# A change to a kernel

A Trainium2 kernel in raw Bass. Each change is traced through the code before it is run; then its result is given, and at the end why.

## The inputs

From the reference program:

~~~python
D_MODEL = 1024
BATCH = 1
SEQ = 512
DEPTH = 2
HEAD_DIM = 64
ROPE_DIMS = HEAD_DIM // 4
ROPE_THETA = 500000.0
Q_BLOCK = 128
CONV_W = 3
CONV_WIDTH = 512
DIFF_HEADS = 4
DIFF_V_DIM = 2 * HEAD_DIM
NSA_HEADS = 8
NSA_GROUPS = 2
NSA_HPG = NSA_HEADS // NSA_GROUPS
CMP_BLOCK = 32
CMP_STRIDE = 16
SEL_BLOCK = 64
SEL_TOPK = 16
N_LOCAL_SEL = 2
WINDOW = 512
PHI_HIDDEN = 128
BRANCH_WIDTH = 512
N_BRANCHES = 3
D_FF = 2816
ALPHA = (2 * DEPTH) ** 0.25
BETA = (8 * DEPTH) ** -0.25
LN_EPS = 1e-5
NEG = -1e30
BIG = 1e30
COL_SIZES = (CONV_WIDTH, CONV_WIDTH, CONV_WIDTH,
             DIFF_HEADS * 2 * HEAD_DIM, DIFF_HEADS * 2 * HEAD_DIM, DIFF_HEADS * DIFF_V_DIM,
             NSA_HEADS * HEAD_DIM, 6 * NSA_GROUPS * HEAD_DIM, N_BRANCHES * NSA_HEADS,
             N_BRANCHES * D_MODEL)
D_IN = sum(COL_SIZES)
SPLIT_POINTS = tuple(int(c) for c in np.cumsum(COL_SIZES)[:-1])
GRID_W = 64
CTX_LEN = 256
EPS = 1e-6
NEG_2 = -1e30
FOURIER_WIDTH = D_MODEL // 2
NA_KH = 8
def setup_inputs(seed=0):
    out = dict(first_inputs(seed))
    for name, value in second_inputs(seed + 1).items():
        if name != "x":
            out[name + "_2"] = value
    return out
def setup_inputs(seed=0):
    import zlib
    import numpy as np
    out = dict(_drawn_inputs(seed))
    spreads = {}
    factors = {'diff_lambda': 6.265,
     'diff_subln': 8.0,
     'nsa_cmp_pos': 7.435,
     'ffn_conv_b': 5.475,
     'ada_b_2': 2.976,
     'norm1_g_2': 8.0,
     'norm2_g_2': 6.324,
     'ev_q_norm_2': 8.0,
     'ev_k_norm_2': 8.0,
     'ev_sink_2': 8.0,
     'od_q_norm_2': 8.0,
     'od_k_norm_2': 8.0,
     'od_rel_bias_2': 25.041}
    for name, (base, spread) in spreads.items():
        noise = np.random.default_rng([zlib.crc32(name.encode()), seed]).standard_normal(out[name].shape)
        drawn = base * np.exp(spread * noise) if base else spread * noise
        out[name] = __import__('jax').numpy.asarray(drawn.astype(out[name].dtype))
    for name, factor in factors.items():
        out[name] = (out[name] * factor).astype(out[name].dtype)
    return out
~~~

## The kernel

This version passes the check below. Parts that the changes do not touch are left out, as marked.

~~~python
import math
from contextlib import ExitStack
import numpy as np
import concourse.bass as bass
from concourse import mybir
F32 = mybir.dt.float32
F32R = mybir.dt.float32r
ALU = mybir.AluOpType
ACT = mybir.ActivationFunctionType
AX = mybir.AxisListType
P = 128
D = 1024
S = 512
# ... lines 14 to 32 left out
    def add(tag, width, fn):
        plan.append((tag, width, fn))
# ... lines 35 to 135 left out
def const_tables():
    f = np.float32
    p = np.arange(P)
    out = {}
    out["ident"] = np.eye(P, dtype=f)
    out["tri"] = np.concatenate([np.zeros((P, 3 * P), f), np.where(p[None, :] > p[:, None], f(NEG), f(0))], axis=1).astype(f)
    inv = (f(500000.0) ** (-np.arange(0, 16, 2, dtype=f) / f(16))).astype(f)
# ... lines 143 to 157 stand in the diff
    prev = np.where(p[None, :] >= p[:, None], f(0), f(NEG)).astype(f)
    after = np.where(p[None, :] <= p[:, None], f(0), f(NEG)).astype(f)
    zero = np.zeros((P, 3 * P), f)
    out["win"] = np.concatenate([zero, prev, after, zero], axis=1)
    out["ones"] = np.ones((P, P), f)
    inv2 = (f(10000.0) ** (-np.arange(16, dtype=f) / f(16))).astype(f)
    tt = np.arange(S)
    ar = ((tt // 64).astype(f)[:, None] * inv2[None, :]).astype(f).astype(np.float64)
# ... lines 166 to 172 stand in the diff
        k = np.arange(n)
        a = 2 * np.pi * ((k[:, None] * k[None, :]) % n) / n
        return np.cos(a), np.sin(a)
    cc, sc = dft(128)
    big.append(("fcs", np.concatenate([cc, sc], axis=1).astype(f)))
# ... lines 178 to 183 left out
    return one, two, big
# ... lines 185 to 199 left out
    return np.concatenate(out, axis=2)
def offsets(pairs):
    out, at = {}, 0
# ... lines 203 to 214 left out
def param_arrays(i):
    b = lambda v: np.broadcast_to(np.asarray(v).reshape(1, -1), (P, np.asarray(v).size))
    fm = lambda v: v.reshape(-1, P).T
# ... lines 218 to 243 left out
        self.free = []
class Ring:
# ... lines 246 to 248 left out
    def next(self):
        b = self.banks[self.n % len(self.banks)]
        self.n += 1
        return b
# ... lines 253 to 257 left out
class Lane:
    def __init__(self, sem):
        self.sem = sem
        self.after = {}
    def begin(self, eng):
        self.eng, self.n, self.seen = eng, 0, {}
    def wait_ge(self, sem, value):
        if value > self.seen.get(sem.name, 0):
            self.seen[sem.name] = value
            self.eng.wait_ge(sem, value)
    def inc(self):
        self.n += 1
        return self.sem, 1
    def own(self):
        return self.sem, self.n
BASE = 16512
M0 = 17800
def build(nc, wts, cst1, cst2, big, par, crow, lamb, xin, xT, ctxT, relb, out):
    plan = panel_plan()
    one, two, bigt = const_tables()
# ... lines 278 to 282 left out
    with ctx:
        def sem(name):
            return ctx.enter_context(nc.semaphore(name))
        def buf(name, shape, off, dt=F32):
            n = int(np.prod(shape[1:]))
            assert off + n <= 53200 and off % 8 == 0, (name, off, n)
            return nc.alloc_sbuf_tensor_at(name, shape, dt, offset=BASE + 4 * off).ap()
        ps = ctx.enter_context(nc.psum_tensor("ps", [P, 8, 512], F32))
        banks = [Bank(ps[:, b, :]) for b in range(8)]
        lanes = {e: Lane(sem("done_" + e)) for e in ("pe", "act", "dve", "pool")}
        order = []
        def add(kind, **fields):
            u = Rec(fields, kind=kind, id=len(order))
            order.append(u)
            return u
        def PE(u):
            return "pe", u.id
        def ACT_(u):
            return "act", u.id
        def DVE(u):
            return "dve", u.id
        def POOL(u):
            return "pool", u.id
        def now(*which):
            return [(e, len(order) - 1) for e in which or ("pe", "act", "dve", "pool")]
        def at(token, less=0):
            where, n = token
            if where in lanes:
                return lanes[where].sem, lanes[where].after.get(n, 0) - less
            return token
# ... lines 313 to 328 left out
        def K(name):
            a, w = coff1[name]
            return CT[:, a:a + w]
# ... lines 332 to 337 left out
        s_raw = [sem(f"s_raw{i}") for i in range(NRAW)]
        s_lt = [sem(f"s_lt{i}") for i in range(NLT)]
        s_ct, s_pt, s_out = sem("s_ct"), sem("s_pt"), sem("s_out")
        s_xk = [sem(f"s_x0{k}") for k in range(4)]
        s_xd = sem("s_xd")
        ident = K("ident")
        tab, prm = (s_ct, 16), (s_pt, 16)
        small, turns, light, lows = [], [], [], []
        tick = [0]
        hook = {"gen": None, "rate": 12}
        def later(queue, wait, fn):
            queue.append((tick[0] + wait, fn))
        def run_later(queue, n=1 << 20, force=False):
            while queue and n and (force or queue[0][0] <= tick[0]):
                queue.pop(0)[1]()
                n -= 1
# ... lines 354 to 387 left out
        st = {"at": 0, "split": 0, "got": 0}
        sent = {0: 0, 1: 0}
        ready = {}
        def pump(most=1 << 20):
            for kind in (0, 1):
                bufs, sems_, free = slots[kind]
                while sent[kind] < len(kinds[kind]) and free[sent[kind] % len(bufs)] is not None:
# ... lines 395 to 398 left out
                    add("load", dst=bufs[slot][:, :w], src=src, sem=sems_[slot], free=free[slot])
# ... lines 400 to 459 left out
        def split(src, h, l, came, free=()):
            return DVE(add("split", src=src, h=h, l=l, came=list(came), free=[t for t in free if t]))
        def evac(dst, src, came, func=None, scale=1.0, bias=0.0, free=()):
            return ACT_(add("evac", dst=dst, src=src, func=func or ACT.Copy, scale=scale, bias=bias, came=list(came), free=list(free)))
# ... lines 464 to 502 left out
        def turn_blocks(b, srcs, came):
            return PE(add("turn_blocks", b=b.ap, srcs=srcs, eye=ident, came=list(came), free=b.free + [tab]))
        stored = [None]
        def fence(*extra, stores=True):
            w = now() + ([stored[0]] if stored[0] and stores else []) + list(extra)
# ... lines 508 to 515 left out
        POOL(add("constants"))
# ... lines 517 to 523 left out
        for k in range(4):
            add("load", dst=X0[:, 2 * k:2 * k + 2, :], src=xT[2 * k * P:(2 * k + 2) * P, :].rearrange("(k p) t -> p k t", p=P),
                sem=s_xk[k], free=[])
        add("load", dst=CT[:, :], src=cst1, sem=s_ct, free=[])
        add("load", dst=PR[:, :], src=par, sem=s_pt, free=[])
        take_up(0)
        run_later(lows, force=True)
# ... lines 531 to 534 left out
        GR, AT = Ring(banks[0:3]), Ring(banks[5:7])
        FR = Ring(banks[0:7])
# ... lines 537 to 539 left out
        s_cb = sem("s_cb")
        add("load", dst=CB[:, :, :], src=crow.rearrange("p (n k) -> p n k", n=2), sem=s_cb, free=[])
        cb_t = evac(CB[:, :, :], CB[:, :, :], [(s_cb, 16)], ACT.Silu)
        def ada_panel(l, q):
            p = get(("ada", l, q), 1)
            for n in range(2):
                half = stat()
                for a in range(2):
# ... lines 548 to 553 left out
                    later(light, 0, one_)
        def mix(l):
# ... lines 556 to 558 left out
            MG = buf(f"mg{l}", [P, 8, S], z0 + 4096)
# ... lines 560 to 573 left out
            PTB = [buf(f"ptb{l}{i}", [P, 1024], z0 + 12552 + 1024 * i) for i in range(2)]
            OB = buf(f"ob{l}", [P, 4, P], z0 + 14600)
            GS = [buf(f"gs{l}{i}", [P, S], z0 + 15112 + 512 * i)[:, :] for i in range(2)]
            GG = buf(f"gg{l}", [P, S], z0 + 16136)[:, :]
            PBY = [buf(f"pby{l}{i}", [P, 1024], M0 + 1024 + 2048 * i) for i in range(2)]
# ... lines 579 to 603 stand in the diff
                    for m, r in enumerate(both_chunks(p, 8, XH, XL, TOK, GR, x_ks, (tag, h) == ("dq", 0))):
                        rope(r[0], dst[:, 2 * h + m, :], tag, scale=SCALE if tag in ("dq", "nq") else 1.0)
            def tm_tile(p, i, width, ring=GR):
                b = ring.next()
                for k in range(8):
# ... lines 609 to 615 left out
            for h in range(2):
                p = get((("dv", h), l), 8)
                for i in range(4):
                    b, t = tm_tile(p, i, 256)
                    dv_t = evac(DV[:, i, h * 256:h * 256 + 256], b.ap[:, 0:256], [t])
# ... lines 621 to 623 left out
            a = evac(LAM[:, 2:4], LAM[:, 0:2], [DVE(u)], ACT.Exp)
            lam_t = DVE(add("lam_end", lam=LAM, came=a, init=LAM_INIT[l]))
            KP = [MG[:, 2 + 2 * i:4 + 2 * i, :].rearrange("p a n -> p (a n)")[:, 0:992].rearrange("p (j g n) -> p j g n", j=16, g=2)
                  for i in range(2)]
            HG = MG[:, 6, 0:128]
            cc_t = [None]
            kp_t = [None, None]
            def kp_add(w_, src, came):
                b = GR.next()
                u = add("block_pos", b=b.ap, kp=KP[w_], src=src, pos=Q(("pos", l))[:, w_ * 16:w_ * 16 + 16], came=came, free=b.free)
                b.free = [DVE(u)]
                kp_t[w_] = DVE(u)
            def phi_panel(w_, half):
                b = banks[7]
                p = get((("phi", w_, half), l), 8)
                for j in range(8):
                    jj = half * 8 + j
                    def one_(j=j, jj=jj):
                        u = add("phi", out=b.ap[:, 0:2 * NCMP], w=p.v[:, j, :], x=KP[w_][:, jj, :, :].rearrange("p g n -> p (g n)"),
                                first=jj == 0, last=jj == 15, weights=p.w, kp=kp_t[w_], free=b.free if jj == 0 else [], end=j == 7)
                        if j == 7:
                            p.done(PE(u))
                            if half == 1:
                                second_layer(w_, b, PE(u))
                    later(small, 2 if half == 0 else 0, one_)
            def second_layer(w_, b, t):
                a = evac(HG[:, w_ * 64:w_ * 64 + 2 * NCMP], b.ap[:, 0:2 * NCMP], [t], ACT.Gelu)
                h_ = [HG[:, w_ * 64 + g * NCMP:w_ * 64 + g * NCMP + NCMP] for g in range(2)]
                if w_ == 0:
                    u = add("phi2", parts=[(b.ap[g * 64:g * 64 + 64, 0:NCMP], Q(("w2k", l)), h_[g]) for g in range(2)], came=a)
                    cc_t[0] = evac(KCP[:, 0:NCMP], b.ap[:, 0:NCMP], [PE(u)])
                else:
                    u = add("phi2", parts=[(b.ap[0:NCMP, 64 * g:64 * g + 64], h_[g], Q(("w2v", l))) for g in range(2)], came=a)
                    cc_t[0] = evac(VCP[0:NCMP, :], b.ap[0:NCMP, 0:P], [PE(u)])
# ... lines 658 to 660 left out
            SA = banks[3:5]
# ... lines 662 to 681 left out
            def turned(src, n, came):
# ... lines 683 to 685 left out
                for k0 in range(0, n, 4):
                    k1 = min(n, k0 + 4)
                    b = AT.next()
# ... lines 689 to 704 left out
            def diff_item(h, i):
# ... lines 706 to 713 left out
                def s3():
# ... lines 715 to 717 left out
                    rs = stat()
                    u = add("diff_out", b=b.ap[:, 0:P], p=PTB[j], v=DV[:, :, h * P:h * P + P], n=i + 1, came=z["t"], v_t=dv_t,
                            free=b.free, o=OB[:, i, :], o_free=of[0], ss=stat(), rr=stat(), rs=rs)
                    ptf[j] = [PE(u)]
                    b.free = [ACT_(u)]
                    def scale():
                        z["o"] = DVE(add("diff_scale", o=OB[:, i, :], rs=rs, by=1.0 - LAM_INIT[l], came=[POOL(u), ACT_(u)]))
                    later(turns, 3, scale)
                    if i == 3:
                        def turn():
                            b2 = AT.next()
                            t = turn_blocks(b2, [OB[:, k, :] for k in range(4)], [z["o"]])
                            of[0] = [t]
                            y_t["b"] = evac(YB[:, h, :], b2.ap, [t], scale=Q(("sub", l)))
                            b2.free = [y_t["b"]]
                        later(turns, 5, turn)
                return s1, weigh, s2, s3
            def cmp_item(c):
# ... lines 736 to 747 left out
                def s2():
# ... lines 749 to 751 left out
                    for g in range(2):
                        b = AT.next()
                        u = add("cmp_turn", b=b.ap, p=z["p"][:, g * 4 * NCMP:g * 4 * NCMP + 4 * NCMP], came=z["w"], free=b.free,
                                pt=PTB[j][0:NCMP, g * S:g * S + S], pt_free=free)
                        z["e"]["free"] = PE(u)
                        b.free = [ACT_(u)]
                        z["t"] += b.free
                def s3():
# ... lines 760 to 762 left out
                    ptf[j] = [PE(u)]
                return s1, weigh, s2, s3
            def nsa_item(c, i, src):
# ... lines 766 to 775 left out
                def s3():
# ... lines 777 to 780 left out
                    ptf[j] = [PE(u)]
                    if last:
                        y_t["c"] = evac(YC[:, c, :], OBK.ap, [PE(u)])
# ... lines 784 to 793 left out
            def diff_part():
                yield from pipeline([diff_item(h, i) for h in range(4) for i in range(4)])
                run_later(turns, force=True)
            def nsa_part():
                its = []
                for c in range(4):
                    its += [cmp_item(c)]
                    its += [nsa_item(c, i, src) for i in range(4) for src in range(2)]
                yield from pipeline(its)
# ... lines 803 to 808 stand in the diff
            rope(r[0], KC, "kc", lambda d: kp_add(0, KC, d))
            r, t = fm_chunk(p, 1, 8, XH, XL, TOK, GR, xw)
            vc_t = evac(VC, r[0].ap, [t])
            r[0].free = [vc_t]
            p.done(t)
# ... lines 814 to 816 left out
            r, t = fm_chunk(p, 0, 8, XH, XL, TOK, GR, xw)
            rope(r[0], KS[:, 0, :], "ks")
            r, t = fm_chunk(p, 1, 8, XH, XL, TOK, GR, xw)
            p.done(t)
            rope(r[0], KS[:, 1, :], "ks")
            phi_panel(0, 1)
            p = get(("vsw", l), 8)
            for i in range(4):
                b, t = tm_tile(p, i, 256)
                vs_t[0] = evac(VS[:, i, :, :].rearrange("p s n -> p (s n)"), b.ap[:, 0:256], [t])
                b.free = [vs_t[0]]
            p.done(t)
            phi_panel(1, 0)
            p = get(("ng", l), 8)
            for i in range(4):
                b, t = tm_tile(p, i, 24)
                b.free = [evac(NG[:, i, :], b.ap[:, 0:24], [t])]
# ... lines 834 to 840 stand in the diff
                    r, t = fm_chunk(p, m, 8, XH, XL, TOK, GR, xw)
                    ab_t = evac(MG[:, m, :], r[0].ap, [r[0].w], free=ab_free[m])
                    r[0].free = [ab_t]
                p.done(t)
                if cp == 0:
                    phi_panel(1, 1)
                for c in (2 * cp, 2 * cp + 1):
                    p = get((("acv", c), l), 8)
                    r, t = fm_chunk(p, 0, 8, XH, XL, TOK, GR, xw)
                    a = evac(GS[0], r[0].ap, [r[0].w], free=gs_free[0])
                    r[0].free = [a]
                    r, t = fm_chunk(p, 1, 8, XH, XL, TOK, GR, xw)
                    p.done(t)
                    b = r[0]
                    u = add("conv", v=b.ap, gs=GS[0], cv=GS[1], acc=GG, ab=MG[:, c % 2, :], taps=Q(("caw", l))[:, 3 * c:3 * c + 3],
                            came=b.w, gate=a, ab_t=ab_t)
                    u2 = add("conv_taps", cv=GS[1], acc=GG, ab=MG[:, c % 2, :], taps=Q(("caw", l))[:, 3 * c:3 * c + 3],
                             came=ACT_(u), ab_t=ab_t)
                    b.free = gs_free[0] = [DVE(u)]
                    ab_free[c % 2] = [DVE(u2)]
                    y_ks.append(split(GG, YH[:, c, :], YL[:, c, :], [DVE(u2)], [stored[0], *diff_end]))
                    if c == 0:
                        run_later(small, force=True)
                        finish_bg()
                        run_later(turns, force=True)
# ... lines 866 to 870 left out
            gs_free = [gs_free[0], ab_free[1]]
            MH, ML = buf(f"mh{l}", [P, 8, S], M0 + 18432, F32R), buf(f"ml{l}", [P, 8, S], M0 + 22528, F32R)
            def branch(br, y_ks, mw=None):
                for mp in range(4):
                    pg, s_ = get((("mg", br, mp), l), 8), []
                    for m in range(2):
                        r, t = fm_chunk(pg, m, 8, XH, XL, TOK, GR, xw)
                        s_.append(evac(GS[m], r[0].ap, [t], ACT.Sigmoid, free=gs_free[m]))
# ... lines 879 to 881 left out
                    for m in range(2):
                        r, t = fm_chunk(pb_, m, 4, YH, YL, TOK, GR, [], y_ks)
                        mo = MG[:, 2 * mp + m, :]
                        u = add("gate", first=br == 0, m=mo, g=GS[m], y=r[0].ap, came=[s_[m], t])
                        r[0].free = gs_free[m] = [DVE(u)]
# ... lines 887 to 901 left out
        def load_x(l, which, where, xres):
            XT = buf(f"xt{l}{which}", [P, 4, D], where)
            s_res = sem(f"s_res{l}{which}")
            add("load", dst=XT[:, :, :], src=xres.rearrange("(i p) n -> p i n", p=P), sem=s_res,
                free=now() + ([stored[0]] if stored[0] else []))
            return XT, (s_res, 16)
        nxd = [0]
        def layer_norm(l, which, tag, act_of, a_ks, xres, pieces, xkeep, piece_done=None):
# ... lines 910 to 912 left out
            run_later(turns, force=True)
# ... lines 914 to 977 left out
            if not last2:
                pg, pb_ = get((("lng", which), l), 1), get((("lnb", which), l), 1)
                for i in range(4):
                    def gain(i=i):
                        u = add("ln_gain", x=XT[:, i, :], g=pg.v[:, 0, :], b=pb_.v[:, 0, :], g_t=pg.w, b_t=pb_.w, came=turned_t[7])
                        if i == 3:
                            pg.done(DVE(u))
                            pb_.done(DVE(u))
                            add("load", dst=xkeep.rearrange("(i p) n -> p i n", p=P), src=XT[:, :, :], sem=s_xd, free=[DVE(u)])
# ... lines 987 to 1012 left out
        s_ct2, s_big, s_xc = sem("s_ct2"), sem("s_big"), sem("s_xc")
# ... lines 1014 to 1016 left out
        SA = buf("sa", [P, 768], M0 + 32768)
        SQ = [buf("sq0", [P, 768], M0 + 34336), buf("sq1", [P, 768], M0 + 33536)]
# ... lines 1019 to 1024 left out
        def square(mc, j, came):
            a, b = span[j]
            dst = SA if mc == 0 else SQ[mc % 2]
# ... lines 1028 to 1047 left out
        def early_tables(free):
            add("load", dst=CT2[:, P:], src=cst2[:, P:], sem=s_ct2, free=free)
        def early_piece(k1, t):
# ... lines 1051 to 1053 left out
            if k1 == 14:
                add("load", dst=XC[:, :, :], src=ctxT.rearrange("(k p) t -> p k t", p=P), sem=s_xc, free=[t])
# ... lines 1056 to 1064 left out
        def second():
            nonlocal tab
            tab, bigw = (s_ct2, 16), (s_big, 16)
            add("load", dst=BT[:, :], src=big, sem=s_big, free=now("pe", "act", "dve"))
            FR = Ring(banks[0:6])
# ... lines 1070 to 1148 left out
            def ffn2(l, ns):
# ... lines 1150 to 1156 left out
                for part, (j0, j1) in enumerate(PARTS):
# ... lines 1158 to 1172 left out
                    for m in range(8 if part < 2 else 7):
# ... lines 1174 to 1176 left out
                        if part == 2 and l == 1:
                            add("load", dst=out[ms[0] * P:ms[-1] * P + P, :].rearrange("(k p) t -> p k t", p=P),
                                src=XX[:, ms[0]:ms[-1] + 1, :], sem=s_out, free=list(xr_t))
            U = [buf(f"u{i}", [P, 256], M0 + 33536 + 256 * i) for i in range(3)]
            UQ = [buf(f"uq{i}", [P, 256], M0 + 34336 + 256 * i) for i in range(2)]
            class Heads:
# ... lines 1183 to 1204 left out
                def scale(self, x):
                    b, nh, w_, tile = x.b, x.nh, x.nh * 64, x.tile
                    u = add("head_scale", u=U[x.n % 3][:, 0:w_], q=UQ[x.n % 2][:, 0:w_], b=b.ap[:, 0:w_], nh=nh,
                            rs=x.rs.rearrange("p (h o) -> p h o", o=1).to_broadcast([P, nh, 64]), came=x.rt,
# ... lines 1209 to 1211 left out
                            sin=K2("r2")[:, tile * 64 + 32:tile * 64 + 64] if x.rope else None, tab=tab)
# ... lines 1213 to 1215 left out
                def turn(self, x):
                    u, b2 = U[x.n % 3], FR.next()
                    t = turn_blocks(b2, [u[:, y * P:y * P + P] for y in range(x.nh // 2)], [x.d])
                    self.u_free[x.n % 3] = [t]
                    b2.free = [x.place(b2, t)]
# ... lines 1221 to 1239 left out
            def attend(pairs, PB, PTB, sets, turn_banks, stages=((0, 0), (1, 1), (4, 5), (2, 3), (3, 4))):
# ... lines 1241 to 1243 left out
                def pair(n, it):
# ... lines 1245 to 1266 left out
                    def s2():
                        z["t"] = []
                        free = ptf[jt]
                        for k0 in range(0, 2 * nk, 4):
# ... lines 1271 to 1273 left out
                            dst, src = PTB[jt][:, k0 * P:k1 * P], b.ap[:, 0:(k1 - k0) * P]
# ... lines 1275 to 1303 left out
            def even():
# ... lines 1305 to 1371 left out
                PTB = [buf(f"ept{i}", [P, 1280], M0 + (6912, 32768)[i]) for i in range(2)]
# ... lines 1373 to 1415 left out
            def odd():
# ... lines 1417 to 1419 left out
                VX = buf("ovx", [P, 4, D], M0 + 4096)
                VC = buf("ovc", [P, 2, D], M0 + 12288)
                hd, last_t = Heads(), {}
                for q in range(12):
# ... lines 1424 to 1426 left out
                    run_later(turns, force=True)
                    for i in range(n):
# ... lines 1429 to 1431 left out
                        if q >= 8:
                            if hd.row:
                                hd.end()
                            dst = (VX[:, i, :] if i < 4 else VC[:, i - 4, :])[:, (q - 8) * 256:(q - 8) * 256 + 256]
                            v_t = evac(dst, b.ap[:, 0:256], [t])
                            b.free = [v_t]
                            continue
                        def place_(b2, t2, i=i, q=q):
                            src = b2.ap[:, 0:256].rearrange("p (a n) -> p a n", a=2)
# ... lines 1441 to 1446 left out
                            for T_, c0, n0, a0, a1, gain in at_:
                                last_t["q"] = evac(T_[:, c0:c0 + 2, n0:n0 + a1 - a0], src[:, :, a0:a1], [t2], scale=gain)
# ... lines 1449 to 1451 left out
                OH = buf("oh", [P, 8, S], M0, F32R)
                OL = buf("ol", [P, 8, S], M0 + 18432, F32R)
                E = buf("oe", [P, 13, 256], M0 + 14336)
                PB = [buf(f"opb{i}", [P, 1024], M0 + 22528 + 1024 * i) for i in range(4)]
# ... lines 1456 to 1462 stand in the diff
                for h in range(4):
                    load_bias(h)
                o_ks, pairs = [None] * 8, []
                for c in range(8):
                    for i in range(4):
# ... lines 1468 to 1470 left out
                        def plus(c=c, i=i):
                            v = [3 * ((2 * c + g) % 4) + (0, 1, 1, 2)[i] for g in range(2)]
                            return [E[:, a::12 - a, :] for a in v]
# ... lines 1474 to 1482 left out
                        pairs.append(dict(
                            w=512, q=[QT[pp, c, i * P:i * P + P] for pp in halves], k=keys, plus=plus,
                            plus_t=[zero_t] + [(s_e[h % 4], 16 * (h // 4 + 1)) for h in (2 * c, 2 * c + 1)], scored=scored, least=[3e38] * 2, sink=None, came=[last_t["q"]],
# ... lines 1486 to 1510 left out
        def pe_program(T, pe):
            def matmul(*a, **kw):
                return T.matmul(*a, skip_group_check=True, **kw)
            for u in order:
                kind = u.kind
                if kind == "dense":
# ... lines 1517 to 1522 left out
                    T.matmul(u.out, u.sh, u.mh, start=u.first, stop=False)
                    T.matmul(u.out, u.sh, u.ml, start=False, stop=False)
                    i = T.matmul(u.out, u.sl, u.mh, start=False, stop=u.last)
                    if u.end:
                        i.then_inc(*pe.inc())
                elif kind == "turn_blocks":
                    for t in u.came + u.free:
                        pe.wait_ge(*at(t))
# ... lines 1531 to 1542 stand in the diff
                    for t in u.free:
                        pe.wait_ge(*at(t))
                    for g in range(2):
                        own, other = slice(g * 64, g * 64 + 64), slice(64 - g * 64, 128 - g * 64)
                        i = T.matmul(u.b[other, :], K("ident")[own, own], u.src[own, :], start=True, stop=True)
# ... lines 1548 to 1556 left out
                elif kind == "phi2":
                    pe.wait_ge(*prm)
                    pe.wait_ge(*at(u.came))
                    for o_, s, m in u.parts:
                        i = T.matmul(o_, s, m, start=True, stop=True)
                    i.then_inc(*pe.inc())
                elif kind == "diff_out":
# ... lines 1564 to 1568 left out
                    for k in range(u.n):
                        i = T.matmul(u.b, u.p[:, k * P:k * P + P], u.v[:, k, :], start=k == 0, stop=k == u.n - 1)
                    i.then_inc(*pe.inc())
                elif kind == "cmp_scores":
                    for t in u.came + u.free:
                        pe.wait_ge(*at(t))
                    for o_, q, k in u.parts:
                        i = T.matmul(o_, q, k, start=True, stop=True)
                    i.then_inc(*pe.inc())
                elif kind == "cmp_turn":
# ... lines 1579 to 1581 left out
                    for i in range(4):
                        m = T.transpose(u.b[0:NCMP, i * P:i * P + P], u.p[:, i * NCMP:i * NCMP + NCMP], K("ident"))
# ... lines 1584 to 1598 left out
                elif kind == "ln_turn":
# ... lines 1600 to 1602 left out
                    i = T.transpose(u.out, u.x, u.eye)
# ... lines 1604 to 1621 left out
                elif kind == "spread":
# ... lines 1623 to 1626 left out
                    T.matmul(u.out, u.ones, u.d, start=True, stop=True).then_inc(*pe.inc())
                elif kind == "dft_channels":
                    for t in u.came + u.free:
                        pe.wait_ge(*at(t))
                    T.matmul(u.out, u.x, u.f, start=True, stop=True).then_inc(*pe.inc())
# ... lines 1632 to 1638 left out
                elif kind == "pair_scores":
                    for t in u.came + u.free:
                        pe.wait_ge(*at(t))
                    for n, group in enumerate(u.groups):
                        if n:
                            pe.wait_ge(*pe.own())
                        for o_, q, k in group:
                            i = T.matmul(o_, q, k, start=True, stop=True)
# ... lines 1647 to 1655 left out
        def act_program(A, act):
            for u in order:
                kind = u.kind
                if kind == "weight_hi":
                    act.wait_ge(*u.came)
# ... lines 1661 to 1666 stand in the diff
                    act.wait_ge(*act.own())
                    A.activation(u.h, u.src, ACT.Copy).then_inc(*act.inc())
                elif kind == "evac":
                    for t in u.came + u.free:
                        act.wait_ge(*at(t))
                    act.wait_ge(*act.own())
                    if u.func == ACT.Copy and u.scale == 1.0:
                        A.activation(u.dst, u.src, ACT.Copy).then_inc(*act.inc())
                    else:
                        act.wait_ge(*prm)
                        A.activation(u.dst, u.src, u.func, scale=u.scale).then_inc(*act.inc())
                elif kind == "fence":
# ... lines 1679 to 1681 left out
                    A.activation(ST[:, 250:251], ST[:, 250:251], ACT.Copy).then_inc(*act.inc())
                elif kind == "diff_out":
                    act.wait_ge(*at(PE(u)))
# ... lines 1685 to 1687 left out
                    A.activation(u.o, u.b, ACT.Square, accum_out=u.ss).then_inc(*act.inc())
                    act.wait_ge(*act.own())
                    A.activation(u.o, u.b, ACT.Copy).then_inc(*act.inc())
                elif kind == "cmp_scores":
                    act.wait_ge(*at(DVE(u)))
                    act.wait_ge(*act.own())
                    A.activation(u.p, u.p, ACT.Exp).then_inc(*act.inc())
                elif kind == "cmp_turn":
                    act.wait_ge(*at(PE(u)))
# ... lines 1697 to 1699 left out
                    A.activation(u.pt, u.b[0:NCMP, :], ACT.Copy).then_inc(*act.inc())
                elif kind == "conv":
# ... lines 1702 to 1704 left out
                    A.activation(u.acc, u.cv, ACT.Copy, scale=u.taps[:, 2:3]).then_inc(*act.inc())
                elif kind == "ln_scale":
                    act.wait_ge(*at(POOL(u)))
                    for half in range(2):
                        x = u.x[:, half * 512:half * 512 + 512]
                        act.wait_ge(*act.own())
                        A.activation(x, x, ACT.Identity, bias=u.rs[:, 14:15], scale=u.rs[:, 15:16]).then_inc(*act.inc())
                elif kind == "ln_last":
# ... lines 1713 to 1715 left out
                    A.activation(u.x, u.b, ACT.Identity, bias=u.bias, scale=u.scale).then_inc(*act.inc())
                elif kind == "ln_split":
# ... lines 1718 to 1722 left out
                    A.activation(u.t, u.b, ACT.Identity, bias=u.bias, scale=u.scale).then_inc(*act.inc())
                    act.wait_ge(*act.own())
                    A.activation(u.h, u.b, ACT.Identity, bias=u.bias, scale=u.scale).then_inc(*act.inc())
                elif kind == "ln_halves":
                    act.wait_ge(*at(u.came))
                    act.wait_ge(*act.own())
                    A.activation(u.h, u.t, ACT.Copy).then_inc(*act.inc())
                elif kind == "up_conv":
# ... lines 1731 to 1734 left out
                    A.activation(u.h, u.b, ACT.Identity, bias=u.bias, scale=u.taps[:, 2:3]).then_inc(*act.inc())
                elif kind == "glu":
                    act.wait_ge(*at(u.came))
                    act.wait_ge(*act.own())
                    A.activation(u.a, u.a, ACT.Gelu).then_inc(*act.inc())
                elif kind == "squares":
# ... lines 1741 to 1744 left out
                    A.activation(u.q, u.x, ACT.Square).then_inc(*act.inc())
                elif kind == "norm_hi":
                    act.wait_ge(*at(u.came))
                    act.wait_ge(*act.own())
                    A.activation(u.h, u.t, ACT.Identity, bias=u.shift).then_inc(*act.inc())
                elif kind == "head_squares":
# ... lines 1751 to 1754 left out
                    A.activation(u.q, u.b, ACT.Square).then_inc(*act.inc())
                elif kind == "pair_scores":
                    for g in range(2):
                        act.wait_ge(*at(DVE(u), 1 - g))
                        act.wait_ge(*act.own())
                        A.activation(u.p[g], u.p[g], ACT.Exp, bias=u.nb[:, g:g + 1], scale=-1.0,
                                     accum_out=u.sum[:, g:g + 1]).then_inc(*act.inc())
                        if u.sink:
                            act.wait_ge(*prm)
                            act.wait_ge(*act.own())
                            A.activation(u.es[:, g:g + 1], u.sink[g], ACT.Exp, bias=u.nb[:, g:g + 1]).then_inc(*act.inc())
                act.after[u.id] = act.n
        def dve_program(V, dve):
            def tt(o_, a, b, op):
                dve.wait_ge(*dve.own())
                V.tensor_tensor(o_, a, b, op).then_inc(*dve.inc())
# ... lines 1771 to 1785 left out
            for u in order:
# ... lines 1787 to 1801 left out
                    dve.wait_ge(*dve.own())
                    V.memset(ST[:, 251:252], 0.0).then_inc(*dve.inc())
                elif kind == "ada_row":
                    dve.wait_ge(*u.came)
                    dve.wait_ge(*at(u.cs))
# ... lines 1807 to 1819 stand in the diff
                    total(u.lam[:, 0:2], u.sc.rearrange("p (a n) -> p a n", a=2))
                elif kind == "lam_end":
                    dve.wait_ge(*at(u.came))
                    tt(u.lam[:, 4:5], u.lam[:, 2:3], u.lam[:, 3:4], ALU.subtract)
                    ts(u.lam[:, 5:6], u.lam[:, 4:5], -1.0, -u.init, ALU.mult, ALU.add)
                elif kind == "block_pos":
                    dve.wait_ge(*at(u.came))
                    dve.wait_ge(*prm)
                    dve.wait_ge(*at(PE(u)))
# ... lines 1829 to 1842 left out
                elif kind == "diff_scale":
                    for t in u.came:
                        dve.wait_ge(*at(t))
                    ts(u.o, u.o, u.rs, u.by, ALU.mult, ALU.mult)
                elif kind == "cmp_scores":
                    dve.wait_ge(*at(PE(u)))
                    dve.wait_ge(*tab0)
# ... lines 1850 to 1853 left out
                    tt(both, u.s, K("cneg").rearrange("p (o n) -> p o n", o=1).to_broadcast([P, 2, 4 * NCMP]), ALU.add)
                    top(u.max, each)
                    tt(each, each, u.max.rearrange("p (i o) -> p i o", o=1).to_broadcast([P, 8, NCMP]), ALU.subtract)
                elif kind == "cmp_weights":
# ... lines 1858 to 1864 left out
                    stt(both, K("cneg").rearrange("p (o n) -> p o n", o=1).to_broadcast([P, 2, 4 * NCMP]), -0.5, both,
# ... lines 1866 to 1898 left out
                elif kind == "ln_scale":
                    dve.wait_ge(*dve.own())
                    V.bn_aggr(u.rs[:, 12:14], u.rs[:, 0:12]).then_inc(*dve.inc())
                    ts(u.rs[:, 14:15], u.rs[:, 13:14], 1.0, 1e-5, ALU.mult, ALU.add)
                    ts(u.rs[:, 12:13], u.rs[:, 12:13], -1.0, None, ALU.mult)
# ... lines 1904 to 1959 left out
                elif kind == "head_scale":
# ... lines 1961 to 1964 left out
                    tt(h3(u.u), h3(u.b), u.rs, ALU.mult)
                    if u.g is not None:
                        tt(h3(u.u), h3(u.u), u.g, ALU.mult)
                    if u.rope:
# ... lines 1969 to 1971 left out
                        cb, sb = (x.rearrange("p (o a n) -> p o a n", o=1, a=2).to_broadcast([P, u.nh, 2, 16]) for x in (u.cos, u.sin))
# ... lines 1973 to 1982 left out
                elif kind == "pair_scores":
                    dve.wait_ge(*at(PE(u)))
# ... lines 1985 to 2000 left out
                elif kind == "evac_dve":
# ... lines 2002 to 2005 left out
                    V.tensor_copy(u.dst, u.src).then_inc(*dve.inc())
                dve.after[u.id] = dve.n
        def pool_program(G, pool):
            def tt(o_, a, b, op):
                pool.wait_ge(*pool.own())
                G.tensor_tensor(o_, a, b, op).then_inc(*pool.inc())
# ... lines 2012 to 2016 left out
            for u in order:
# ... lines 2018 to 2023 left out
                    G.memset(ONE, 1.0).then_inc(*pool.inc())
                elif kind == "fence":
                    for t in u.all:
                        pool.wait_ge(*at(t))
# ... lines 2028 to 2033 stand in the diff
                elif kind == "diff_out":
                    pool.wait_ge(*at(ACT_(u)))
                    ts(u.rr, u.ss, 1.0 / P, 1e-5, ALU.mult, ALU.add)
                    inv_sqrt(u.rs, u.rr)
                elif kind == "ln_scale":
                    pool.wait_ge(*at(DVE(u), 1))
                    inv_sqrt(u.rs[:, 15:16], u.rs[:, 14:15])
                    pool.wait_ge(*at(DVE(u)))
                    tt(u.rs[:, 14:15], u.rs[:, 12:13], u.rs[:, 15:16], ALU.mult)
# ... lines 2043 to 2046 left out
                elif kind == "rms_root":
                    pool.wait_ge(*at(DVE(u)))
                    inv_sqrt(u.rs, u.rr)
                elif kind == "head_squares":
                    pool.wait_ge(*at(DVE(u)))
                    ts(u.rr, u.ss, u.by, u.eps, ALU.mult, ALU.add)
                    inv_sqrt(u.rs, u.rr)
                pool.after[u.id] = pool.n
        def sp_program(Y, sp):
            for u in order:
                if u.kind == "load":
                    for t in u.free:
                        sp.wait_ge(*at(t))
                    Y.dma_start(u.dst, u.src).then_inc(u.sem, 16)
            sp.wait_ge(s_xd, 16 * nxd[0])
            sp.wait_ge(s_out, 16 * 7)
        tab0 = (s_ct, 16)
# ... lines 2064 to 2089 left out
def host_arrays(i):
    one, two, big = const_tables()
# ... lines 2092 to 2098 left out
    return dict(
        wts=np.concatenate(panels), cst1=c(np.concatenate([v for _, v in one], axis=1)),
# ... lines 2101 to 2103 left out
        lamb=c(np.broadcast_to(i["diff_lambda"][:, [0, 2, 1, 3]].reshape(DEPTH, 1, 256), (DEPTH, P, 256))), xin=c(i["x"][0]), xT=c(i["x"][0].T), ctxT=c(i["ctx_2"][0].T), relb=c(rb))
def kernel(**inputs):
# ... lines 2106 to 2113 left out
    return np.ascontiguousarray(np.asarray(r.results[0]["out_0"]).T).reshape(1, S, D)
~~~

## The check

Each version is built for the chip and then run in the instruction-level simulator with its race detector on. The run must end, and the outputs must be finite and agree with the reference within bounds. A version can fail by a data race, a semaphore race, a deadlock, NaN or inf, wrong values, a read of memory that it has not written, or a refusal by the build. The simulator fills memory that was never written with NaN and refuses most reads of bytes that still belong to an earlier tile.

## Change 1, to the kernel above

~~~diff
--- before.py
+++ after.py
@@ -143,15 +143,13 @@
     ang = (np.arange(S, dtype=f)[:, None] * inv[None, :]).astype(f)
     cos = np.cos(ang.astype(np.float64)).astype(f)
     sin = np.sin(ang.astype(np.float64)).astype(f)
-    ct, st, rot = np.ones((P, S), f), np.zeros((P, S), f), np.zeros((P, P), f)
+    ct, st = np.ones((P, S), f), np.zeros((P, S), f)
     for h in range(2):
         for d in range(8):
             a, b = h * 64 + d, h * 64 + 8 + d
             ct[a], ct[b] = cos[:, d], cos[:, d]
-            st[a], st[b] = sin[:, d], sin[:, d]
-            rot[b, a] = -1.0
-            rot[a, b] = 1.0
-    out["rc"], out["rs"], out["rot"] = ct, st, rot
+            st[a], st[b] = -sin[:, d], sin[:, d]
+    out["rc"], out["rs"] = ct, st
     t = np.arange(S).reshape(4, P).T
     ok = (np.arange(NCMP) * 16 + 31)[None, None, :] <= t[:, :, None]
     out["cneg"] = np.where(ok, f(0), f(NEG)).astype(f).reshape(P, -1)
@@ -166,7 +164,7 @@
     ac = ((tt % 64).astype(f)[:, None] * inv2[None, :]).astype(f).astype(np.float64)
     e = np.concatenate([np.cos(ar), np.cos(ac), np.sin(ar), np.sin(ac)], axis=1).astype(f)
     out["r2"] = e.reshape(4, P, 64).transpose(1, 0, 2).reshape(P, -1)
-    one = [(k, out[k]) for k in ("ident", "tri", "rc", "rs", "rot", "cneg")]
+    one = [(k, out[k]) for k in ("ident", "tri", "rc", "rs", "cneg")]
     two = [(k, out[k]) for k in ("ident", "ones", "win", "r2")]
     big = []
     def dft(n):
@@ -579,25 +577,32 @@
             PBV = buf(f"pbv{l}", [P, 2048], z0 + 4096)
             junk[0] = MG[:, 7, :]
             fw = fence(stores=False)
-            tmp, t1 = GS
             xw = [x_ready]
             s_lam = sem(f"s_lam{l}")
             LB = PB[:, 0:256]
             add("load", dst=LB, src=lamb[l], sem=s_lam, free=fw)
             rt = {}
-            tmp_free = [[]]
+            s_sw = [sem(f"s_sw{l}{j}") for j in range(2)]
+            Y0 = buf(f"y0{l}", [P, S], M0)[:, :]
+            swapped = [GG, MG[:, 2, :]]
+            z = POOL(add("zeros", bufs=swapped, came=fw))
+            tmp_free, sw_free, ropes = [[], []], [[z], [z]], [0]
             def rope(b, dst, key, then=None, scale=1.0):
                 run_later(turns, force=True)
-                a = evac(tmp, b.ap, [b.w], scale=scale, free=tmp_free[0])
+                j, sw = ropes[0] % 2, swapped[ropes[0] % 2]
+                ropes[0] += 1
+                came = s_sw[j], 64 * ((ropes[0] + 1) // 2)
+                a = evac(GS[j], b.ap, [b.w], scale=scale, free=tmp_free[j])
                 b.free = [a]
-                def turn():
-                    b2 = GR.next()
-                    u = add("rope", b=b2.ap, tmp=tmp, t1=t1, dst=dst, came=a, free=b2.free)
-                    b2.free = tmp_free[0] = [DVE(u)]
+                add("rope_swap", src=GS[j], dst=sw, sem=s_sw[j], came=a, free=sw_free[j])
+                add("rope_own", tmp=GS[j], dst=dst, came=a)
+                def other():
+                    u = add("rope_other", sw=sw, dst=dst, came=came)
+                    tmp_free[j] = sw_free[j] = [DVE(u)]
                     rt[key] = DVE(u)
                     if then:
                         then(DVE(u))
-                later(turns, 3, turn)
+                later(turns, 6, other)
             def rope_chunks(tag, dst):
                 for h in range(2):
                     p = get(((tag, h), l), 8)
@@ -803,6 +808,9 @@
             held[:] = [Rec(a=2048, n=2048, free=stored[0])] if stored[0] else []
             hook["gen"], hook["rate"] = diff_part(), 5
             rope_chunks("nq", NQ)
+            run_later(turns, force=True)
+            swapped[1] = Y0
+            sw_free[1] = [POOL(add("zeros", bufs=[Y0], came=[stored[0]] if stored[0] else []))]
             KC, VC = MG[:, 0, :], MG[:, 1, :]
             p = get(("kvc", l), 8)
             r, t = fm_chunk(p, 0, 8, XH, XL, TOK, GR, xw)
@@ -834,7 +842,7 @@
             p.done(t)
             ng_t[0] = evac(NG[:, :, :], NG[:, :, :], b.free, ACT.Sigmoid)
             y_ks, diff_end = [], []
-            ab_free, gs_free = [kp_t, kp_t], [tmp_free[0], tmp_free[0]]
+            ab_free, gs_free = [kp_t, kp_t], [tmp_free[0], tmp_free[1]]
             for cp in range(2):
                 p = get((("ab", cp), l), 8)
                 for m in range(2):
@@ -1456,7 +1464,7 @@
                 PTB = [buf(f"opt{i}", [P, 1024], M0 + 32768 + 1024 * i) for i in range(2)]
                 s_e = [sem(f"s_e{i}") for i in range(4)]
                 e_free = [w] * 4
-                zero_t = POOL(add("zeros", bufs=(E[:, 12, :],)))
+                zero_t = POOL(add("zeros", bufs=(E[:, 12, :],), came=[]))
                 def load_bias(h):
                     e_ = E[:, 3 * (h % 4):3 * (h % 4) + 3, :].rearrange("p v n -> p (v n)")
                     add("load", dst=e_, src=relb[h], sem=s_e[h % 4], free=e_free[h % 4])
@@ -1531,12 +1539,6 @@
                     for j, s in enumerate(u.srcs):
                         i = T.transpose(u.b[:, j * P:j * P + P], s, u.eye)
                     i.then_inc(*pe.inc())
-                elif kind == "rope":
-                    pe.wait_ge(*at(u.came))
-                    pe.wait_ge(*tab0)
-                    for t in u.free:
-                        pe.wait_ge(*at(t))
-                    T.matmul(u.b, K("rot"), u.tmp, start=True, stop=True).then_inc(*pe.inc())
                 elif kind == "block_pos":
                     pe.wait_ge(*at(u.came))
                     pe.wait_ge(*tab0)
@@ -1661,6 +1663,12 @@
                     for t in u.free:
                         act.wait_ge(*at(t))
                     A.activation(u.h, u.raw, ACT.Copy).then_inc(*act.inc())
+                elif kind == "rope_swap":
+                    act.wait_ge(*at(u.came))
+                    for t in u.free:
+                        act.wait_ge(*at(t))
+                    for a, b in ((0, 8), (8, 0), (64, 72), (72, 64)):
+                        A.dma_start(u.dst[a:a + 8, :], u.src[b:b + 8, :]).then_inc(u.sem, 16)
                 elif kind == "split":
                     for t in u.came + u.free:
                         act.wait_ge(*at(t))
@@ -1807,13 +1815,14 @@
                     dve.wait_ge(*prm)
                     dve.wait_ge(*dve.own())
                     V.tensor_tensor_reduce(u.junk, u.w, u.c, 1.0, u.to, ALU.mult, ALU.add, u.sum).then_inc(*dve.inc())
-                elif kind == "rope":
+                elif kind == "rope_own":
                     dve.wait_ge(*at(u.came))
                     dve.wait_ge(*tab0)
-                    tt(u.t1, u.tmp, K("rc"), ALU.mult)
-                    dve.wait_ge(*at(PE(u)))
-                    tt(u.tmp, u.b, K("rs"), ALU.mult)
-                    tt(u.dst, u.t1, u.tmp, ALU.add)
+                    tt(u.dst, u.tmp, K("rc"), ALU.mult)
+                elif kind == "rope_other":
+                    dve.wait_ge(*u.came)
+                    tt(u.sw, u.sw, K("rs"), ALU.mult)
+                    tt(u.dst, u.dst, u.sw, ALU.add)
                 elif kind == "lam_dots":
                     dve.wait_ge(*u.came)
                     tt(u.sc, u.lb[:, 0:128], u.lb[:, 128:256], ALU.mult)
@@ -2028,6 +2037,8 @@
                     pool.wait_ge(*pool.own())
                     G.memset(ST[:, 252:253], 0.0).then_inc(*pool.inc())
                 elif kind == "zeros":
+                    for t in u.came:
+                        pool.wait_ge(*at(t))
                     for z in u.bufs:
                         pool.wait_ge(*pool.own())
                         G.memset(z[tuple([slice(None)] * len(z.shape))], 0.0).then_inc(*pool.inc())
~~~

### Trace

1. Hunks in order.
- `const_tables`: `rot` is dropped and the sign moves into `st`. `one` loses 128 columns.
- `mix` head: `tmp`/`t1` become `GS[j]`. New are `s_sw[0..1]`, `Y0` ([P,512] at M0) and `swapped = [GG, MG[:, 2, :]]`, with a `zeros` on Pool.
- `rope`: a PE matmul becomes `rope_swap` (4 ACT DMAs), `rope_own` and `rope_other` (DVE). The delay goes from 3 to 6.
- After `nq`: `swapped[1] = Y0`, zeroed by Pool.
- `gs_free` takes both `tmp_free` entries.
- `odd`: `zeros` gets `came=[]`.
- PE loses `rope`, ACT gains `rope_swap`, DVE gains two kinds, and the Pool `zeros` gains waits.

2. Does the arithmetic agree? The old matmul gives row a = `rot[b, a]` * tmp[b] = -tmp[b], and row b = +tmp[a], each times +sin. The new copy puts src rows 8..15 in dst 0..7 and src 0..7 in 8..15, likewise 64/72. Then `st[a]` = -sin and `st[b]` = +sin multiply them. Row 3 is -x[11] sin and row 11 is +x[3] sin, both as before. The pairs (0,8),(8,0),(64,72),(72,64) cover all d for both h. Equal.

3. What of the other 96 rows of `sw`? They are multiplied by st = 0, so they must be finite. `zeros` writes all 128 rows of GG and MG[:, 2, :] before use, and later in-place products keep 0*0 = 0. `Y0` is zeroed too. No NaN arises unless something else writes these buffers meanwhile.

4. Table space: `one` shrinks. `offsets` and the loaded arrays derive from the same list, and the only `K("rot")` printed goes away with the PE branch. Lines left out might name it; none printed does.

5. Semaphore counts. Each swap adds 4 x 16 = 64. Rope 0: j=0, `ropes`=1, value 64*(2//2)=64. Rope 1: j=1, 64*(3//2)=64. Rope 2: j=0, 128. Rope 11: j=1, 64*(13//2)=384, its sixth use. Ropes 12, 13, 14 are kc, ks, ks: j=0 with 448, j=1 with 448, j=0 with 512. Every wait equals the full total for its use number. The Trainium skill (DMA: Bandwidth & Descriptors) warns that in-flight DMAs sharing a semaphore can meet a partial threshold. Here the wait is for the sum of all four, so a partial count cannot reach it.

6. Can the next round's increments come before the previous wait? `rope` begins with `run_later(turns, force=True)`, so the previous `other` is always in `order` and `tmp_free[j]` is set. The ACT `evac` into `GS[j]` waits for DVE `rope_other` of the same j, which came after its `wait_ge`. The following `rope_swap` sits behind it on ACT. For rope 13, `sw_free[1]` is a Pool token and no longer names the DVE, but `tmp_free[1]` was not reset and still carries rope 11's `rope_other`. Ordered.

7. Reading `GS[j]`: `rope_swap` waits `at(u.came)`, the completion of the evac, before issuing; being on the same queue would not be enough. `rope_own` waits for the same token. The next overwrite of `GS[j]` waits for `rope_other`, behind `wait_ge(*u.came)` and behind `rope_own` through `dve.own()`. Both readers are covered.

8. Writing `sw`: the DMA waits `sw_free[j]`: first the Pool zero token, then DVE `rope_other`. The DVE reads the zero rows after the DMA semaphore, and that DMA was issued after ACT waited for Pool, so the zero writes are ordered by chain. The first `zeros` waits `fw`, already used as an iterable in `free=fw`.

9. Removed waits. The old DVE code waited `PE(u)` before writing `dst`, and PE also waited `b2.free`. Now `rope_own` writes `dst` after the evac only. The evac waits `b.w`, the end of the projection on PE. The destinations are filled after `fence`; KC = MG[:, 0, :] has no printed earlier use in the layer. `rope_other` has no `tab0` wait, but its `rope_own` did on the same queue. The new code takes no bank in the turn, and `b.free = [a]` still guards the source bank.

10. MG[:, 2, :] is also the start of `KP[0]`. `block_pos` writes it after kc. Before that, `run_later(turns, force=True)` and `swapped[1] = Y0` retire it, and its last user, rope 11's `rope_other`, is on DVE like `block_pos`. If `PBV` at z0+4096 covered it too, KC, VC and KP would already occupy those words in that phase while `diff_part` runs, so diff items using PBV would have clashed before. `junk` is MG[:, 7, :], disjoint.

11. `Y0` is M0..M0+512. `PBY` begins at M0+1024 and M0+3072: disjoint. Its zeros wait for `stored[0]`, the pending store; the split into YH waits for the same token. Placements of YH, YL, YB are left out. If YH[:, 0, :] is on those words, its writer waits `DVE(u2)`, later on DVE than every `rope_other`. A YB there would matter since `diff_part` writes it; the printed lines do not place it.

12. GG: `conv` writes it from ACT after DVE work that follows the last `rope_other`. GS[0] is guarded by `gs_free`, read after the last ks turn, for the vsw and ng panels lie between. GS[1] is a conv buffer, touched after that turn.

13. Could delay 6 leave `kp_t[0]` None when `phi` runs (delay 2)? The VC chunk of 8 k-steps lies between the kc rope and the panel. Where `tick` advances is left out; if per k-step, the turn fires within that chunk. If per chunk it would be late, but a hook rate of 12 or 5 suggests fine ticks. The `dk` turns have the whole `dv` phase before `diff_part` starts.

14. Legality: the copies are SBUF to SBUF, fp32, issued from ACT, with no cast; 8-partition rows at any start are DMA territory. The DVE operands are full 128-partition tiles starting in quadrant 0. The Pool memset touches SBUF only. Four more semaphores over two layers is small growth.

15. Deadlock: `rope_swap` waits for earlier DVE and Pool units, and `rope_other` for an earlier ACT unit. All edges point backward in `order`; Pool's wait for `stored[0]` points to an earlier store. No cycle.

16. Weighing: no printed line yields a fault. The riskiest access is `Y0` over the M0 area, closed for the pending store by `came=[stored[0]]` and for the later split by `DVE(u2)`. Remaining doubt lies in the unseen placement of YB, the tick grain, and any unseen `zeros` unit without `came`. The forecast is a pass.

Verdict before the run: it passes the check (chance of passing: 77 in 100).

### Result

The version read memory that it had not written, or went out of bounds.

~~~text
RuntimeError: Attempt to read data for sbuf tensor mg0_83 (id: 40) accessed memory that's partially uninitialized
~~~

## Trying a fix

The message names `mg0_83`, the `MG` buffer of layer 0, and says that part of what is read was never written. `z = POOL(add("zeros", bufs=swapped, came=fw))` stores the list object itself in the unit. After `nq`, `swapped[1] = Y0` changes that same list, and `pool_program` walks `u.bufs` only later. So the first `zeros` clears `GG` and `Y0`, never `MG[:, 2, :]`. Each odd-numbered rope up to 11 captured `sw` as `MG[:, 2, :]`; its four copies fill rows 0..15 and 64..79, and at the first of them, rope 1, `tt(u.sw, u.sw, K("rs"), ALU.mult)` then reads all 128 rows, 96 of them unwritten. The unit must keep the two buffers of the moment it is recorded. A copy of the list there does that, and leaves the later switch to `Y0` as intended. The other printed `zeros` units receive fresh lists or tuples.

~~~diff
--- before.py
+++ after.py
@@ -586,5 +586,5 @@
             Y0 = buf(f"y0{l}", [P, S], M0)[:, :]
             swapped = [GG, MG[:, 2, :]]
-            z = POOL(add("zeros", bufs=swapped, came=fw))
+            z = POOL(add("zeros", bufs=list(swapped), came=fw))
             tmp_free, sw_free, ropes = [[], []], [[z], [z]], [0]
             def rope(b, dst, key, then=None, scale=1.0):
~~~

Pool now clears `GG` and `MG[:, 2, :]` behind `fw`, and both first swaps wait for `z`, so every row that `rope_other` reads is written. `Y0` keeps its own later memset. Instruction and semaphore counts stay the same, and no space is added. The remaining risk is a clash that this fault hid: left-out lines may place `PBV` over `MG[:, 2, :]`, or something live over `Y0`. The exact match with the message outweighs that. Chance of passing: 82 in 100.

The patched version passed the check.

The run confirms that the copied list cures the fault: `MG[:, 2, :]` is cleared before its first swap, and the check passed; the patched version was not run on a chip. The patch keeps the whole change and adds no wait. `Y0` is no longer cleared early by the first unit, only by its own. The forecast's `PBV` and `Y0` clashes, both guesses at left-out lines, did not show. No second place to mend is printed.

## Why change 1 failed

A record keeps a reference to a mutable list, and the engine programs read the record after `mix` has been traced. An assignment into that list counts even for units recorded before it. The rule is Python's, and the code decides the case.

Before the change `rope` had no partly filled buffer to clear: it wrote `tmp`, the bank, `t1` and `dst` in full, and the printed `zeros` unit took the tuple `(E[:, 12, :],)`.

On a chip (not run) the 96 rows would hold leftover bytes. Times a zero sine, finite leftovers add nothing, but NaN or inf bits would put NaN into `dst`. What lies there first is not printed, so harm is unclear.

The trace in hindsight. Step 3 went wrong: "`zeros` writes all 128 rows of GG and MG[:, 2, :] before use". It took the list as it stood at the `add` call. Step 8 built its chain "the zero writes are ordered" on the same assumption. Step 10 noted `swapped[1] = Y0` and treated it only as retiring the old buffer.

The printed lines showed it: `add` does `Rec(fields, ...)` on the arguments as given, while `split` wraps its own as `list(came)`.

Step 11's "Its zeros wait for `stored[0]`" holds only for the second `zeros` unit. In the failing version the first unit clears `Y0` as well, behind `fw`, which comes from `fence(stores=False)`. Step 16's "no printed line yields a fault" was wrong. It named `Y0` as the riskiest access, but `Y0` is zeroed in both the failing and the patched version. The semaphore totals of step 5 recount correctly: 64, 64, 128, 384, 448, 448, 512. Step 10's remark that diff items using `PBV` "would have clashed before" was not established from printed lines, and no run showed a fault there.

To carry over. Where a builder records units and emits instructions from them later, check each list or other mutable object passed to a record for a later in-place change. Resolve its contents at emission time before counting its buffers as written.
